# One model layer: retention, latent attention over paged cache, gated output

A Trainium2 kernel in Tile, and a series of changes to it. Each change is traced through the code, then its result is given.

The kernel first turns and normalises nine token tiles of the input: `turn_tile` transposes a tile on TensorE, and `scale_tile` writes its 128 columns (32 for the sample tile 8) of the high and low halves in `xn`. The `latents` loop walks `order`, turning and scaling tiles ahead while `latent_tile` multiplies a scaled tile by the latent weights. `beside` interleaves gate projections from the generator `fill`, drawing products in proportion to the costs that `latents` yields; each `gemm` of `fill` covers the 1056 columns in thirds of 352, with eight products per third. Paged attention, retention heads, latent-attention heads and the output projections follow. Data dependencies follow the order in which the code issues accesses to a tile, and `issue_after` adds ordering edges on one engine.

## The inputs

The reference program's inputs, by name, type and shape:

~~~text
x_prompt: float32 [1, 1024, 1024]
x_sample: float32 [8, 4, 1024]
cache_ckv: float32 [1, 640, 128, 256]
cache_krope: float32 [1, 640, 128, 64]
state_ret: float32 [1, 8, 4, 256, 512]
page_table: int32 [8, 64]
p_prompt: float32 [1, 1, 1024, 256]
p_sample: float32 [1, 8, 4, 256]
ln_w: float32 [1, 1024]
w_in: float32 [1, 1024, 9920]
q_norm_w: float32 [1, 384]
w_uq: float32 [1, 384, 1536]
kv_norm_w: float32 [1, 256]
w_ukv: float32 [1, 256, 2048]
ret_gn_w: float32 [1, 2048]
w_down_ret: float32 [1, 2048, 1024]
w_down_mla: float32 [1, 1024, 1024]
w_out: float32 [1, 1024, 1024]
w_ple_gate: float32 [1, 1024, 1024]
w_ple_proj: float32 [1, 256, 1024]
final_norm_w: float32 [1024]
~~~

## The kernel

This version passes the check below. Parts that the changes do not touch are left out, as marked.

~~~python
from contextlib import ExitStack, nullcontext
from itertools import islice
import numpy as np
import concourse.bass as bass
import concourse.tile as tile
from concourse import mybir
from concourse._compat import with_exitstack
F32 = mybir.dt.float32
F32R = mybir.dt.float32r
BF16 = mybir.dt.bfloat16
I32 = mybir.dt.int32
AF = mybir.ActivationFunctionType
ALU = mybir.AluOpType
AX = mybir.AxisListType
PSUM = bass.MemoryType.PSUM
DRAM = bass.MemoryType.DRAM
P = 128
D = 1024
SEQ = 1024
NB = 8
NS = 4
NR = NB * NS
NT = SEQ + NR
TH = NT // 3
PAST = 8192
PAGE = 128
NPG = PAST // PAGE
HR = 4
DK = 256
DV = 512
HM = 8
NOPE = 128
ROPE = 64
QL = 384
KL = 256
PLE = 256
EPS = 1e-6
MSC = float((NOPE + ROPE) ** -0.5)
NEG = -1e30
C_RQ, C_RK, C_RV, C_RG, C_LAT, C_MG, C_GA, C_GB = 0, 1024, 2048, 4096, 6144, 6848, 7872, 8896
NLAT = QL + KL + ROPE
def _log_g():
    return np.log1p(-np.exp2(-5.0 - np.arange(HR, dtype=np.float32))).astype(np.float32).astype(np.float64)
# ... lines 44 to 51 left out
def _constants():
    at, total = _layout()
    c = np.zeros((P, total), np.float64)
    def put(name, val, rows=P):
        o, w = at[name]
        c[:rows, o:o + w] = val
# ... lines 58 to 65 left out
    put("maskS", np.tile(np.concatenate([np.where(same & (rt[:, None] <= rt[None, :]), np.exp(-(rt[:, None] + 1.0) * g), 0.0) / 16
# ... lines 67 to 85 left out
    def angle(half):
        e = -(np.arange(half, dtype=np.float32) / np.float32(half))
        inv = np.power(10000.0, e.astype(np.float64)).astype(np.float32)
        return (pos[:, None] * inv[None, :]).astype(np.float32).astype(np.float64)
# ... lines 90 to 93 left out
    ropeM = np.concatenate([np.cos(am), np.sin(am)], 1).reshape(9, P, ROPE).transpose(1, 0, 2)
    f = lambda a: np.ascontiguousarray(a.astype(np.float32))
    return f(c), f(ropeR), f(ropeM)
def woven(*streams):
    live = [[g, float(total), 0.0] for g, total in streams]
    while live:
        s = min(live, key=lambda e: e[2] / e[1])
        cost = next(s[0], None)
        if cost is None:
# ... lines 103 to 106 left out
def beside(main, total, fill, budget):
    done = used = 0.0
    for cost in main:
        done += cost
        while used < budget * min(done / total, 1.0):
            cost = next(fill, None)
            if cost is None:
                budget = 0.0
                break
            used += cost
# ... lines 117 to 128 left out
def run(g):
    for _ in g:
        pass
@with_exitstack
def decode_step(ctx: ExitStack, tc: tile.TileContext, A: dict, O: dict):
    nc = tc.nc
    pe, act, dve, pool, sp = nc.tensor, nc.scalar, nc.vector, nc.gpsimd, nc.sync
    const = ctx.enter_context(tc.tile_pool(name="const", bufs=1))
    wst = ctx.enter_context(tc.tile_pool(name="wst", bufs=2))
    dram = ctx.enter_context(tc.tile_pool(name="scratch", bufs=1, space=DRAM))
    psm = ctx.enter_context(tc.tile_pool(name="psm", bufs=2, space=PSUM))
    banks = {}
    def open_banks():
        banks["x"] = ctx.enter_context(ExitStack())
        banks["pool"] = banks["x"].enter_context(tc.tile_pool(name="ps", bufs=3, space=PSUM))
    def mm():
        return psm.tile([P, 512], F32, tag="mm", name="mm", bufs=2)
    def tr():
        return banks["pool"].tile([P, 512], F32, tag="tr", name="tr", bufs=3)
    def ac():
        return banks["pool"].tile([P, 512], F32, tag="ac", name="ac", bufs=3)
    open_banks()
    def slots(pl, tag, bufs):
        return lambda name, shape=(P, NT), dt=F32R: pl.tile(list(shape), dt, tag=tag, name=name, bufs=bufs)
    def b32(ap):
        return ap.bitcast(F32)
    def hi_pool(out, src):
        return pool.tensor_scalar(out, src, 1.0, 1.0, op0=ALU.mult, op1=ALU.mult)
    def lo_of(out, src, hi):
        return dve.tensor_tensor(out=out, in0=src, in1=b32(hi), op=ALU.subtract)
    at, total = _layout()
    cst = const.tile([P, at["turn"][0]], F32, name="cst")
    def C(name, i=0, w=None, rows=P):
        o, ww = at[name]
        w = ww if w is None else w
        return cst[:rows, o + i * w:o + (i + 1) * w]
    ident = C("ident")
    ropeM = const.tile([P, 9, ROPE], F32, name="ropeM")
    nhalf = C("nhalf")
    gnw = const.tile([P, HR * DV // P], F32, name="gnw")
    lnw = const.tile([P, D // P], F32, name="lnw")
    olS = const.tile([P, HM, NR], F32, name="olS")
    gaD = [dram.tile([P, NT], F32, tag=f"ga{f}", name=f"ga{f}") for f in range(8)]
    gbD = [dram.tile([P, NT], F32, tag=f"gb{f}", name=f"gb{f}") for f in range(8)]
    mgD = [dram.tile([P, NT], F32, tag=f"mg{f}", name=f"mg{f}") for f in range(8)]
    gtD = [dram.tile([P, 4, NT], F32, tag=f"gt{h}", name=f"gt{h}") for h in range(HR)]
    goD = [dram.tile([DV // 32, 32, NT], F32, tag=f"go{h}", name=f"go{h}") for h in range(HR)]
    latD = dram.tile([NLAT // 32, 32, SEQ], F32, tag="latD", name="latD")
    xTD = dram.tile([P, 8, NT], F32, tag="xTD", name="xTD")
    pTD = dram.tile([PLE // 32, 32, NT], F32, tag="pTD", name="pTD")
    x1D = dram.tile([NT, D], F32, tag="x1D", name="x1D")
    w_in = A["w_in"][0]
    def small(pl, tag, w=1, bufs=4):
        return pl.tile([P, w], F32, tag=tag, name=tag, bufs=bufs)
    def rstd_of(pl, ss, n, scale, by=pool, w=1):
        v = small(pl, f"rs_v{w}", w, 4 if w == 1 else 2)
        by.tensor_scalar(v[:n], ss[:n], scale, EPS, op0=ALU.mult, op1=ALU.add)
        r = small(pl, f"rs_r{w}", w, 4 if w == 1 else 2)
        pool.tensor_tensor(out=r[:n], in0=v[:n], in1=nhalf[:n].to_broadcast([n, w]), op=ALU.pow)
        return r
    hi_by, in_order, staged_last, splits = [hi_pool], [False], [], []
    def stage(src, hi, lo):
        n = int(np.prod(hi.shape[1:]))
        raw = wst.tile([P, 512], F32, tag="wr", name="wr", bufs=2)[:, :n]
# ... lines 193 to 196 left out
        if in_order[0]:
            for ins in staged_last:
                tc.keep_in_program_order(ins)
    def wtiles():
        return tuple(wst.tile([P, 8, P], F32R, tag=t, name=t, bufs=2) for t in ("wh", "wl"))
    def load_w(src, nk):
        hi, lo = wtiles()
        src = src.rearrange("(k p) f -> p k f", p=P)
        for k in range(0, nk, 4):
            ks = slice(k, min(k + 4, nk))
            stage(src[:, ks], hi[:, ks], lo[:, ks])
        return hi, lo
    last_mac = []
    def mac(out, w, x, first, last):
        wh, wl = w
        xh, xl = x
        pe.matmul(out, wh, xh, start=first, stop=False)
        pe.matmul(out, wh, xl, start=False, stop=False)
        last_mac[:] = [pe.matmul(out, wl, xh, start=False, stop=last)]
        return last_mac[0]
    def gemm(w, xs, evac, nk, thirds_=range(3)):
        for j in thirds_:
            ps = mm()
            sl = slice(j * TH, (j + 1) * TH)
            for k in range(nk):
                mac(ps[:, :TH], (w[0][:, k, :], w[1][:, k, :]), (xs[k][0][:, sl], xs[k][1][:, sl]), k == 0, k == nk - 1)
                if k == nk - 1:
                    evac(j, ps[:, :TH], sl)
                yield 0.441
    xph = ctx.enter_context(ExitStack())
    xp = xph.enter_context(tc.tile_pool(name="xn", bufs=1, side="right", reuse_waits="tile"))
    xn = [tuple(xp.tile([P, NT], F32R, tag=f"x{s}{k}", name=f"x{s}{k}") for s in "hl") for k in range(8)]
    ph = ExitStack()
    p1 = ph.enter_context(tc.tile_pool(name="p1", bufs=2, reuse_waits="tile"))
    qnw = p1.tile([P, QL], F32, tag="qnw", name="qnw", bufs=1)
    kvw = p1.tile([P, KL], F32, tag="kvw", name="kvw", bufs=1)
    def rows(t):
        return P if t < 8 else NR
    def x_rows(t, cols=slice(None)):
        if t < 8:
            return A["x_prompt"][0, t * P:(t + 1) * P, cols]
        return A["x_sample"].rearrange("b t d -> (b t) d")[:, cols]
    wlat = []
    xts = {}
    def load_x(t):
        xt = p1.tile([P, D], F32, tag="xt", name="xt", bufs=4)
        sp.dma_start(xt[:rows(t)], x_rows(t))
        xts[t] = xt
    lat_raws = []
    def ask_lat(k):
        raw = p1.tile([P, NLAT], F32, tag="wlr", name="wlr", bufs=5)
        sp.dma_start(raw, w_in[k * P:(k + 1) * P, C_LAT:C_LAT + NLAT])
        lat_raws.append(raw)
    def load_lat(k):
        if k == len(lat_raws):
            ask_lat(k)
        hi, lo = (p1.tile([P, NLAT], F32R, tag=f"wl{s}{k}", name=f"wl{s}{k}", bufs=1) for s in "hl")
        raw = lat_raws[k]
        (act.copy if k in (0, 4, 6) else hi_pool)(hi, raw)
        lo_of(lo, raw, hi)
        wlat.append((hi, lo, raw))
    first_scale, last_turn = [], []
    def turn_input(t, src, dst, nf, by=act.copy):
        n = rows(t)
        turned = []
        for half in range(0, nf, 4):
            st = p1.tile([P, 4, P], F32, tag="turn", name="turn", bufs=4)
            w = min(4, nf - half)
            pt = tr()
            with tc.issue_after(first_scale[0].ins) if t == 8 else nullcontext():
                for i in range(w):
                    last_turn[:] = [pe.transpose(pt[:, i * P:i * P + n], src[:n, (half + i) * P:(half + i + 1) * P], ident[:n, :n])]
            by(st[:, :w, :n], pt[:, :w * P].rearrange("p (a b) -> p a b", a=w)[:, :, :n])
            sp.dma_start(dst[:, half:half + w, t * P:t * P + n], st[:, :w, :n])
            turned.append(st)
        return turned
    def turn_blocks(dst, st, src, t, n):
        st = st.rearrange("p (b r) -> p b r", r=32)
        dve.transpose(st[:n], src[:n].rearrange("p (b r) -> p b r", r=32))
        for a in range(0, n, 32):
            sp.dma_start(dst[:, :, t * P + a:t * P + a + 32].rearrange("b i t -> i b t"), st[a:a + 32])
    def turn_p(t):
        n = rows(t)
        pl, tp = (wst.tile([P, PLE], F32, tag="gev", name=name, bufs=2) for name in ("pl", "tp"))
        sp.dma_start(pl[:n], A["p_prompt"][0, 0, t * P:(t + 1) * P, :] if t < 8 else A["p_sample"].rearrange("l b t c -> (l b t) c"))
        turn_blocks(pTD, tp, pl, t, n)
    turned = {}
    def turn_tile(t):
        n = rows(t)
        xt = xts.pop(t)
        ss = small(p1, "ss")
        xs = p1.tile([P, D], F32, tag="xs", name="xs", bufs=1)
        act.activation(xs[:n], xt[:n], AF.Square, accum_out=ss[:n])
        r = rstd_of(p1, ss, n, 1.0 / D, dve if t == 0 else pool)
        if t == 8:
            r8 = small(p1, "r8", 1, 1)
            pool.tensor_copy(r8[:n], r[:n])
            r = r8
        turned[t] = r, turn_input(t, xt, xTD, D // P, dve.tensor_copy if t == 0 else act.copy)
    scales = {}
    def scale_of(t):
        n, r = rows(t), turned[t][0]
        scales[t] = tr()[:, :n]
        with tc.issue_after(last_mac[0].ins) if last_mac else nullcontext():
            first_scale.append(pe.matmul(scales[t], r[:n].to_broadcast([n, P]), ident[:n, :n], start=True, stop=True))
    def scale_tile(t, between=None):
        n = rows(t)
        if t not in scales:
            scale_of(t)
        (r, parts), scale = turned.pop(t), scales.pop(t)
        ys = [p1.tile([P, 4, P], F32, tag="y", name="y", bufs=2) for _ in parts]
        for y, st in zip(ys, parts):
            dve.tensor_tensor(out=y[:, :, :n], in0=st[:, :, :n], in1=scale.unsqueeze(1).to_broadcast([P, 4, n]), op=ALU.mult)
        for half, y in enumerate(ys):
            for q in range(4):
                k = half * 4 + q
                src = y[:, q, :n]
                hi = xn[k][0][:, t * P:t * P + n]
                act.activation(hi, src, AF.Copy, scale=lnw[:, k:k + 1])
                dve.scalar_tensor_tensor(out=xn[k][1][:, t * P:t * P + n], in0=src, scalar=lnw[:, k:k + 1],
                                         in1=b32(hi), op0=ALU.mult, op1=ALU.subtract)
                if between:
                    between(k)
    def rope_nat(out, z, t, n, pl, nh, tag):
        cos = ropeM[:n, t, 0:32].unsqueeze(1).to_broadcast([n, nh, 32])
        sin = ropeM[:n, t, 32:64].unsqueeze(1).to_broadcast([n, nh, 32])
        t1 = pl.tile([P, nh, 32], F32, tag=tag + "1", name=tag + "1", bufs=1)
        t2 = pl.tile([P, nh, 32], F32, tag=tag + "2", name=tag + "2", bufs=1)
# ... lines 325 to 332 left out
    lp = lph.enter_context(tc.tile_pool(name="latS", bufs=1, side="right", reuse_waits="tile"))
    latS = lp.tile([NR, NLAT], F32, name="latS")
    idx = lp.tile([P, NB * NPG // 16], I32, name="idx")
    NG = NLAT // 4
    def sample_latents(k):
        for r in range(4):
            pe.matmul(few[0][r * NR:(r + 1) * NR, :NG], few[1][:, k], wlat[k][2][:, r * NG:(r + 1) * NG], start=k == 0, stop=k == 7,
                      tile_position=(0, r * NR), skip_group_check=True)
    def latent_tile(t, steps={}, turned_={}):
        n = rows(t)
        if t < 8:
            pq, pk = ac(), ac()
            parts = ((pq, 0, QL), (pk, QL, KL + ROPE))
            for k, (ps, lo, w) in ([(k, p) for k in range(8) for p in parts] if t == 0 else [(k, p) for p in parts for k in range(8)]):
                xk = tuple(v[:, t * P:t * P + n] for v in xn[k])
                wk = tuple(v[:, lo:lo + w] for v in wlat[k][:2])
                place = lo > 0, k
                with tc.issue_after(turned_[place].ins) if place in turned_ else nullcontext():
                    ins = mac(ps[:n, :w], xk, wk, k == 0, k == 7)
                if place in steps:
                    scale_tile(steps[place])
                if t == 0 and lo:
                    with tc.issue_after(ins.ins):
                        sample_latents(k)
        else:
            raw = p1.tile([NR, NLAT], F32, tag="la", name="las", bufs=3)
            for r in range(4):
                act.activation(raw[:, r * NG:(r + 1) * NG], few[0][r * NR:(r + 1) * NR, :NG], AF.Copy)
            dve.tensor_scalar(raw, raw, few[2][:NR], None, op0=ALU.mult)
            pq, pk = raw[:, :QL], raw[:, QL:]
        la = latS if t == 8 else p1.tile([P, NLAT], F32, tag="la", name="la", bufs=3)
        cq, kv, kr = la[:n, 0:QL], la[:n, QL:QL + KL], la[:n, QL + KL:NLAT].unsqueeze(1)
        for src, dst, w, nw in ((pq[:n, :QL], cq, QL, qnw), (pk[:n, :KL], kv, KL, kvw)):
            ss = small(p1, "ss2")
            act.activation(dst, src, AF.Square, accum_out=ss[:n])
            with tc.issue_after(splits[0].ins) if t == 7 else nullcontext():
                r = rstd_of(p1, ss, n, 1.0 / w)
            dve.scalar_tensor_tensor(out=dst, in0=src, scalar=r[:n], in1=nw[:n], op0=ALU.mult, op1=ALU.mult)
        rope_nat(kr, pk[:n, KL:KL + ROPE].unsqueeze(1), t, n, p1, 1, "kro")
        if t < 8:
            sp.dma_start(O["ckv_prompt"][0, 0, t * P:(t + 1) * P, :], kv)
            sp.dma_start(O["krope_prompt"][0, 0, t * P:(t + 1) * P, :], la[:, QL + KL:])
            turn_blocks(latD, p1.tile([P, NLAT], F32, tag="lt", name="lt", bufs=2), la, t, P)
        else:
            sp.dma_start(O["ckv_sample"].rearrange("l b t c -> (l b t) c"), kv)
            sp.dma_start(O["krope_sample"].rearrange("l b t c -> (l b t) c"), la[:n, QL + KL:])
    last_store = []
    def gate_tiles(*groups, held=None, by_pool=0):
# ... lines 381 to 383 left out
        for n, (_, dst, func) in enumerate(todo):
            def store(ps, sl, dst, func, n=n):
                t = wst.tile([P, TH], F32, tag="gev", name="gev", bufs=2)
# ... lines 387 to 389 left out
                if n < by_pool:
                    with tc.issue_after(splits[n].ins) if n > 1 else nullcontext():
                        last_store[:] = [pool.dma_start(dst[:, sl], t)]
                else:
                    act.dma_start(dst[:, sl], t)
            def evac(j, ps, sl, n=n, dst=dst, func=func):
                if held is not None and n + 1 == len(todo) and j == 2:
                    held.append((store, ps, sl, dst, func))
                else:
                    store(ps, sl, dst, func)
            for i, cost in enumerate(gemm(w, xn, evac, 8)):
                if i == 3 and n + 1 < len(todo):
                    w = load_w(todo[n + 1][0], 8)
                    splits.append(staged_last[0])
                yield cost
    def chain(*gs):
        for g_ in gs:
            yield from g_
    fill = gate_tiles((C_GA, gaD, range(8), AF.Copy), (C_GB, gbD, range(8), AF.Copy),
                      (C_RG, [t[:, f, :] for t in gtD for f in range(4)], range(16), AF.Silu), (C_MG, mgD, range(5), AF.Silu), by_pool=4)
    def page_rows():
        pt_all = wst.tile([P, NB * NPG], I32, tag="wr", name="pt_all", bufs=2)
        sp.dma_start(pt_all, A["page_table"].rearrange("b n -> (b n)").unsqueeze(0).to_broadcast([P, NB * NPG]))
        yield
        own = wst.tile([P, NB * NPG], F32, tag="wr", name="own", bufs=2)
        dve.tensor_copy(own, pt_all)
        own = own.rearrange("p (i g) -> p i g", g=16)
        dve.tensor_tensor(out=own, in0=own, in1=C("page").unsqueeze(1).to_broadcast([P, NB * NPG // 16, 16]), op=ALU.mult)
        row = small(p1, "row", NB * NPG // 16, 1)
        dve.tensor_reduce(out=row, in_=own, axis=AX.X, op=ALU.add)
        dve.tensor_scalar(idx, row, C("mod"), None, op0=ALU.add)
# ... lines 421 to 430 left out
    for k in range(3, 5):
        ask_lat(k)
    load_x(2)
    turn_tile(0)
    load_lat(0)
    scale_of(0)
    turn_tile(8)
    scale_tile(0, lambda k: load_lat(k + 1) if k < 7 else None)
    order = [0, 1, 8, 2, 3, 4, 5, 6, 7]
    few = [mm(), wst.tile([P, 8, NR], F32, tag="gev", name="xS", bufs=2), turned[8][0]]
    for half, st in enumerate(turned[8][1]):
# ... lines 442 to 445 left out
    sp.dma_start(ropeM, A["ropeM"])
    turn_tile(order[1])
    scale_tile(order[1])
    def latents():
        table = page_rows()
        for n, t in enumerate(order):
            if n + 4 < 9:
                load_x(order[n + 4])
            pinned = {}
            if n == 3:
                pinned[0, 0] = last_turn[0]
            if 0 < n < 7:
                turn_tile(order[n + 2])
                pinned[(0, 4) if n == 1 else (1, 0)] = last_turn[0]
            latent_tile(t, {0: {}, 1: {(1, 2): order[3]}, 2: {}, 7: {}, 8: {}}.get(n, {(0, 4): order[min(n + 1, 8)]}), pinned)
            if n == 0:
                scale_tile(order[2])
            if n == 6:
                yield 3.0
                scale_tile(order[8])
            if n == 1:
                sp.dma_start(cst[:, head:], A["consts"][:, head:at["turn"][0]])
                sp.dma_start(gnw, A["ret_gn_w"][0].rearrange("(f p) -> p f", p=P))
            if n in (4, 6):
                next(table)
            if n == 2:
                next(fill)
            yield {6: 4.4, 8: 13.9}.get(n, 0.0)
    beside(latents(), 3 * 7.1, fill, 36)
    ph.close()
    ph = ExitStack()
    p3 = ph.enter_context(tc.tile_pool(name="p3", bufs=1, reuse_waits="tile"))
    NSEQ, NJ, NA = 4, 10, 16
    def big(name, shape, rows_=P):
        return p3.tile([rows_, *shape], F32, tag="craw", name=name, bufs=4)
    def mid(name, shape):
        return p3.tile([P, *shape], F32, tag="mid", name=name, bufs=2)
    def ring(name):
        return p3.tile([P, 4, 512], F32, tag="kt", name=name, bufs=2)
    qlT = p3.tile([P, 2, NB, 32], F32, name="qlT")
    kvST = p3.tile([P, 2, NR], F32, name="kvST")
    krST = p3.tile([ROPE, NR], F32, name="krST")
    qrT = p3.tile([ROPE, NB, 32], F32, name="qrT")
    q4D = dram.tile([P, NJ, NSEQ, 32], F32, tag="q4D", name="q4D")
    accD = [dram.tile([P, KL], F32, tag=f"accD{n}", name=f"accD{n}") for n in range(3)]
    def q4_tile():
        return p3.tile([P, NJ, NSEQ, 32], F32, tag="q4", name="q4", bufs=1)
    Q = {}
    def sample_queries():
# ... lines 495 to 504 left out
        for c in range(4):
            sp.dma_start(wq[c], A["w_uq"][0, :, c * 384:(c + 1) * 384].rearrange("(k p) f -> p k f", p=P))
        wk = room[1][:, 1152:3200].rearrange("p (c h d) -> p c h d", c=2, h=HM)
        for c in range(2):
            sp.dma_start(wk[:, c], A["w_ukv"][0, c * P:(c + 1) * P, :].rearrange("p (h d) -> p h d", h=HM)[:, :, :NOPE])
        yield 6.0
        qs = room[2][:NR, :1536].rearrange("p (h d) -> p h d", h=HM)
        qq = room[2][:, 1536:2304]
        qr = qq[:NR, :512].rearrange("p (h d) -> p h d", h=HM)
        qnT = qq[:, 512:768].rearrange("p (h r) -> p h r", h=HM)
        ps = mm()
        for k in range(3):
            for c in range(4):
                pe.matmul(ps[c * NR:(c + 1) * NR, :384], cqT[:, k, :], wq[c][:, k], start=k == 0,
                          stop=k == 2, tile_position=(0, c * NR), skip_group_check=True)
        yield 2.0
        for c in range(4):
# ... lines 522 to 532 left out
        for h in range(HM):
            pt = tr()
            for c in range(2):
                pe.transpose(pt[:, c * P:(c + 1) * P], wk[:, c, h, :], ident)
            (act.copy if h % 2 else dve.tensor_copy)(wkT[:, h, :], pt[:, :KL])
            yield 0.5
        pl = mm()
        for c in range(2):
            for h in range(HM):
                o = (c * HM + h) * NR
                pe.matmul(pl[:, o:o + NR], wkT[:, h, c * P:(c + 1) * P], qnT[:, h, :], start=True, stop=True)
            dve.tensor_copy(qlT[:, c].rearrange("p b (h t) -> p h b t", t=NS),
                            pl[:, c * HM * NR:(c + 1) * HM * NR].rearrange("p (h b t) -> p h b t", h=HM, b=NB))
# ... lines 546 to 556 left out
        for n in range(5):
            px = tr()
            for i in range(2):
                j = 2 * n + i
                o = px[:, i * 256:(i + 1) * 256]
                if j < 8:
                    pe.matmul(o, sel[:, j % 4], qlT[:, j // 4].rearrange("p b r -> p (b r)"), start=True, stop=True)
                else:
                    pe.matmul(o, sel[:ROPE, i], qrT.rearrange("p b r -> p (b r)"), start=True, stop=True)
            src = px.rearrange("p (i g s r) -> p i g s r", i=2, g=2, s=NSEQ)
            dve.tensor_copy(q4[:, 2 * n:2 * n + 2], src[:, :, 0])
# ... lines 568 to 575 left out
    def gather(b, jj, c, r):
        at_ = b * (NPG // NA) + jj
        off = bass.IndirectOffsetOnAxis(ap=idx[:, at_:at_ + 1], axis=0)
        first = {0: splits[2], 1: last_store[0]}.get(at_ % (NPG // NA) if b < 2 else None)
        with tc.issue_after(first.ins) if first else nullcontext():
            pool.indirect_dma_start(out=r, out_offset=None, in_=rows_r, in_offset=off)
        pool.indirect_dma_start(out=c, out_offset=None, in_=rows_c, in_offset=off)
    def new_tokens(g):
        H = P // 2
        st = {}
        acc = st["acc"] = p3.tile([P, KL], F32, tag="acc", name="acc", bufs=2)
        l = st["l"] = p3.tile([P, 1], F32, tag="l", name="l", bufs=2)
        nm = st["nm"] = p3.tile([P, 1], F32, tag="nm", name="nm", bufs=4)
        with tc.issue_after(splits[2].ins) if g < 2 else nullcontext():
            for x, val in ((acc, 0.0), (l, 0.0), (nm, -NEG)):
                pool.memset(x[H:], val)
        sc = xb()
        rows2 = slice(2 * g, 2 * g + 2)
        for c in range(2):
            pe.matmul(sc[:H, :NR], qlT[:, c, rows2, :].rearrange("p b r -> p (b r)"), kvST[:, c, :], start=c == 0, stop=False)
        pe.matmul(sc[:H, :NR], qrT[:, rows2, :].rearrange("p b r -> p (b r)"), krST, start=False, stop=True)
        yield 0.5
        pn = p3.tile([P, NR], F32, tag="pn", name="pn", bufs=1)[:H]
        o = at["new"][0] + NR - 8 - 8 * g
        dve.tensor_tensor(out=pn, in0=sc[:H, :NR], in1=cst[:H, o:o + NR], op=ALU.add)
        dve.tensor_reduce(out=nm[:H], in_=pn, axis=AX.X, op=ALU.max, negate=True)
        act.activation(pn, pn, AF.Exp, bias=nm[:H], accum_out=l[:H])
        yield 2.0
        pt = xb()
        pe.transpose(pt[:NR, :H], pn, ident[:H, :H])
        pnT = p3.tile([NR, P], F32, tag="pnT", name="pnT", bufs=1)
        dve.tensor_copy(pnT[:, :H], pt[:NR, :H])
        yield 2.0
        pv = xb()
        pe.matmul(pv[:H, :KL], pnT[:, :H], latS[:, QL:QL + KL], start=True, stop=True)
        act.copy(acc[:H], pv[:H, :KL])
        yield 1.0
        return st
    def past_keys(g, jj, st):
        rr = [p3.tile([P, NA * ROPE], F32, tag="rr", name="rraw", bufs=2) for _ in range(2)]
# ... lines 616 to 621 left out
        sc = psg.tile([P, 4, 512], F32, tag="sc", name="sc", bufs=1)
        steps = [8, *range(0, 8, 2)]
        for n, j in enumerate(steps):
            kt = ring("kt")
            for i in range(2):
# ... lines 627 to 629 left out
            for q in range(4):
                qs_ = slice(32 * q, 32 * q + 32)
                for v in range(4):
                    pe.matmul(sc[32 * v:32 * v + 32, q, :], Q["q4"][qs_, j + v // 2, 2 * (g % 2) + v % 2, :], kt[qs_, v, :], start=n == 0,
                              stop=n == NJ // 2 - 1, tile_position=(32 * q, 32 * v), skip_group_check=True)
            if n + 1 < len(steps):
                yield 2.5
        sums = mid("sums", (4, 8, 32))
        acc, l, nm = st["acc"], st["l"], st["nm"]
        nm2 = p3.tile([P, 1], F32, tag="nm", name="nm", bufs=4)
        for half in range(2):
# ... lines 641 to 643 left out
            act.copy(out, odd)
            dve.tensor_tensor_reduce(out=out, in0=even, in1=out, scale=-1.0, scalar=nm[hs], op0=ALU.add, op1=ALU.min, accum_out=nm2[hs])
        st["nm"] = nm2
        pr = mid("pr", (8, 4, 32))
        lb = p3.tile([P, 1], F32, tag="lb", name="lb", bufs=2)
        act.activation(pr.rearrange("p n q x -> p q n x"), sums, AF.Exp, scale=-1.0, bias=nm2, accum_out=lb)
        corr = p3.tile([P, 1], F32, tag="corr", name="corr", bufs=2)
# ... lines 651 to 661 left out
        for n in range(8):
            for v in range(4):
                pe.matmul(pv[32 * v:32 * v + 32, :KL], pT[:, n, 32 * v:32 * v + 32], keys[v % 2][:, 8 * (v // 2) + n, :], start=n == 0,
                          stop=n == 7, tile_position=(0, 32 * v), skip_group_check=True)
        dve.scalar_tensor_tensor(out=acc, in0=acc, scalar=corr, in1=pv[:, :KL], op0=ALU.mult, op1=ALU.add)
        yield 1.0
    def ended(g, st):
        acc, l, nm = st["acc"], st["l"], st["nm"]
        def other(x):
            y = p3.tile([P, 1], F32, tag="other", name="other", bufs=2)
            for o in (0, 64):
                dve.tensor_copy(y[o:o + 64], x[64 - o:128 - o])
            return y
        m2 = p3.tile([P, 1], F32, tag="m2", name="m2", bufs=1)
        dve.tensor_tensor(out=m2, in0=nm, in1=other(nm), op=ALU.min)
        w = p3.tile([P, 1], F32, tag="w", name="w", bufs=1)
        act.activation(w, nm, AF.Exp, scale=-1.0, bias=m2)
# ... lines 679 to 686 left out
    def page_attention():
# ... lines 688 to 703 left out
        for g, out in enumerate((*outs, last)):
            pt = xb()
            for c in range(2):
                pe.matmul(pt[:, c * 64:(c + 1) * 64], out[:, c * P:(c + 1) * P], both, start=True, stop=True)
            for c in range(2):
                dve.tensor_copy(olT[:, c, :, 2 * g:2 * g + 2, :], pt[:, c * 64:(c + 1) * 64].rearrange("p (b h t) -> p h b t", b=2, h=HM))
# ... lines 710 to 723 left out
    psg = gph.enter_context(tc.tile_pool(name="psg", bufs=1, space=PSUM, reuse_waits="tile"))
    def xb():
        return psg.tile([P, 512], F32, tag="x", name="x", bufs=2)
# ... lines 727 to 733 left out
    qk8 = qph.enter_context(tc.tile_pool(name="qk8", bufs=1, reuse_waits="tile"))
    qkA, qkB = slots(qk8, "qkA", 4), slots(qk8, "qkB", 4)
    ph = ExitStack()
    p4 = ph.enter_context(tc.tile_pool(name="p4", bufs=1, reuse_waits="tile"))
    turn = p4.tile([P, P], F32, name="turn")
    sp.dma_start(turn, A["consts"][:, at["turn"][0]:])
    xS = p4.tile([P, 8, NR], F32, name="xS")
    for k in range(8):
        pool.tensor_tensor(out=xS[:, k], in0=b32(xn[k][0][:, SEQ:]), in1=b32(xn[k][1][:, SEQ:]), op=ALU.add)
    vs = p4.tile([P, DV], F32, name="vs")
    pool.memset(vs, 0.0)
    tok = slots(p4, "tok", 4)
    cosR, sinR = (p4.tile([P, NT], F32, tag=n, name=n) for n in ("cosR", "sinR"))
# ... lines 747 to 750 left out
    kD = [dram.tile([2 * P, SEQ], F32, tag=f"kD{i}", name=f"kD{i}") for i in range(2)]
    def head_qk(h, X):
        cols = [col + h * DK + m * P for col in (C_RQ, C_RK) for m in range(2)]
        ws = []
        def ask():
            if cols:
                col = cols.pop(0)
                ws.append(load_w(w_in[:, col:col + P], 8))
        ask()
        for name in "qk":
            dst = X[name] = [tok(f"{name}{m}", dt=F32) for m in range(2)]
            def first(j, ps, sl, dst=dst):
                act.copy(dst[0][:, sl], ps)
            def second(j, ps, sl, dst=dst, name=name):
                x = wst.tile([P, TH], F32, tag="gev", name="rx", bufs=2)
# ... lines 766 to 768 left out
                t = [p4.tile([P, TH], F32, tag=f"rt{i}", name=f"rt{i}", bufs=1) for i in range(2)]
# ... lines 770 to 775 left out
                if name == "k":
                    n = min(TH, SEQ - j * TH)
                    ts = slice(j * TH, j * TH + n)
                    def keep(n=n, ts=ts):
                        kb = p4.tile([P, 2, TH], F32, tag="qc", name="kb", bufs=1)[:, :, :n]
                        for m in range(2):
                            dve.transpose(kb[:, m].rearrange("p (b r) -> p b r", r=32), dst[m][:, ts].rearrange("p (b r) -> p b r", r=32))
                        sp.dma_start(kD[h % 2][:, ts].rearrange("(m p) t -> p m t", p=P), kb)
                    if h and j == 1:
                        kept.append(keep)
                    else:
# ... lines 787 to 792 left out
            own = X[name + "S"] = p4.tile([P, 2, NR], F32, tag=name + "S", name=name + "S", bufs=2)
            for m in range(2):
                pool.tensor_copy(own[:, m], dst[m][:, SEQ:])
    def head_w(h, X):
        parts = [[sl_("wv", (P, 2, DV)) for _ in range(4)] for sl_ in (qkA, qkB)]
        X["W"] = [tuple(part[k // 2][:, k % 2, :] for part in parts) for k in range(8)]
        for k in range(8):
            stage(w_in[k * P:(k + 1) * P, C_RV + h * DV:C_RV + (h + 1) * DV], *X["W"][k])
            yield 1.0
    def values_of(c, X, V):
        ps = mm()
        for k in range(8):
            mac(ps, tuple(x[:, c * P:(c + 1) * P] for x in xn[k]), X["W"][k], k == 0, k == 7)
            if k < 7:
                yield 0.69
# ... lines 808 to 812 left out
    def group_norm(po, n, qd, qd2):
# ... lines 814 to 816 left out
        aggregate = dve.bn_aggr(out=mv[:n], in_=st6[:n])
        with tc.issue_after(aggregate.ins):
            while kept:
                kept.pop()()
# ... lines 821 to 828 left out
        on = p4.tile([P, DV], F32, tag="row", name="on", bufs=2)
# ... lines 830 to 832 left out
    def turn_out(h, on, n, t0, room=(p4, "g", 3)):
        st = room[0].tile([P, DV], F32, tag=room[1], name="g", bufs=room[2]).rearrange("p (b r) -> p b r", r=32)
        dve.transpose(st, on.rearrange("p (b r) -> p b r", r=32))
        turned_out.append((h, st, n, t0))
# ... lines 837 to 845 left out
    def pair(name, w, bufs, rows_=P):
        return tuple(p4.tile([rows_, w], F32R, tag=name + s, name=name + s, bufs=bufs) for s in "hl")
    def prompt_chunks(h, X):
        q, k = X["q"], X["k"]
        V = {}
        gC = float(np.exp(P * lg[h]))
        S = p4.tile([P, 2 * DV], F32, tag="S", name="S", bufs=1)
        T = {}
        kd = C("kd", h, 1)
        def front(c):
# ... lines 856 to 860 left out
            sm = p4.tile([P, P], F32, tag="smr", name="smr", bufs=1)
# ... lines 862 to 877 left out
        def back(c, parts):
            sl = slice(c * P, (c + 1) * P)
            smh, sml, kh, kl = parts
            vh, vl = V.pop(c)
            old = T.get("S")
            for m in range(2):
                ms, vs = slice(m * P, (m + 1) * P), slice(m * DV, (m + 1) * DV)
# ... lines 885 to 891 left out
            if c:
                qc = p4.tile([P, 2, TH], F32R, tag="qc", name="qc", bufs=1)
# ... lines 894 to 899 left out
            if c < 7:
                Sh, Sl = T["S"] = tuple(p4.tile([P, 2 * DV], F32R, tag="st", name=f"St{n}", bufs=4) for n in "hl")
# ... lines 902 to 916 left out
            if h + 1 == HR and c >= 6:
                store_out(sp)
        def ahead(u):
            for cost in u:
                if cost is None:
                    return
                yield cost
# ... lines 924 to 966 left out
    def states(h, i, m):
        pairs = []
        for half in range(2):
            if h + 1 == HR and i:
                st = tok("st", (P, 2, DV), F32)
            else:
                st = p4.tile([P, 2, DV], F32, tag="st", name="st", bufs=4)
# ... lines 974 to 976 left out
    def sample_weights(h, k):
        raw = p4.tile([P, DV], F32, tag="vn" + "hl"[k % 2], name="wvS", bufs=2)
        sp.dma_start(raw, w_in[k * P:(k + 1) * P, C_RV + h * DV:C_RV + (h + 1) * DV])
        return raw
    def two_weights(h, k, tag):
        raw = p4.tile([P, 2, DV], F32, tag=tag, name="wvS2")
        sp.dma_start(raw, w_in[k * P:(k + 2) * P, C_RV + h * DV:C_RV + (h + 1) * DV].rearrange("(s p) e -> p s e", p=P))
        return [raw[:, i, :] for i in range(2)]
    def sample_state(h, X):
# ... lines 986 to 988 left out
        ks = p4.tile([P, 2, 4, 4, 8], F32, tag="knh", name="ks", bufs=2)
# ... lines 990 to 994 left out
        kt = p4.tile([P, DK], F32, tag="knl", name="kt", bufs=2)
        act.activation(kt, pt[:, :DK], AF.Copy, scale=C("kdS", h, 1))
        ks = p4.tile([P, 2, 4, NR], F32, tag="knh", name="ks2", bufs=2)
# ... lines 998 to 1002 left out
        sm = p4.tile([P, 4, NR], F32, tag="smr", name="sms", bufs=1)
# ... lines 1004 to 1006 left out
        qm = p4.tile([P, 2, 4, 2, 32], F32, tag="row", name="qm", bufs=2)
# ... lines 1008 to 1027 left out
        vr, vst = (p4.tile([P, DV], F32R, tag="vnh", name=n, bufs=2) for n in ("vr", "vst"))
        dve.tensor_copy(vr, pt)
        dve.scalar_tensor_tensor(out=vst, in0=b32(vr), scalar=C("minus", 1, 1), in1=pt, op0=ALU.mult, op1=ALU.add)
        kr = p4.tile([P, DK], F32R, tag="knl", name="kr", bufs=2)
# ... lines 1032 to 1034 left out
        for i in range(2):
            kxs.append(p4.tile([P, DK], F32R, tag="knh", name="kx", bufs=2))
# ... lines 1037 to 1069 left out
    HB = 4
    def rope_weights(h0):
# ... lines 1072 to 1075 left out
        for k in range(3):
            if k % 2 == 0:
                raws_ = wst.tile([P, 2, HB, ROPE], F32, tag="wr", name="wr", bufs=2)
# ... lines 1079 to 1084 left out
    def head_in(h, X):
        return woven((head_qk(h, X), 42.3), (head_w(h, X), 8.0))
    X, first_w = {}, []
    run(head_in(0, X))
    for h in range(HR):
# ... lines 1090 to 1103 left out
            def early(cost):
                first_w.extend(rope_weights(0))
                yield cost
# ... lines 1107 to 1110 left out
        X = nxt
# ... lines 1112 to 1115 left out
    ot = slots(mph.enter_context(tc.tile_pool(name="mla", bufs=1, side="right", reuse_waits="tile")), "ot", HM)
# ... lines 1117 to 1119 left out
    latp = latph.enter_context(tc.tile_pool(name="lat", bufs=1, side="right", reuse_waits="tile"))
    wide = latp.tile([P, 9 * NT], F32R, name="wide")
    p5 = ph.enter_context(tc.tile_pool(name="p5", bufs=1, reuse_waits="tile"))
# ... lines 1123 to 1125 left out
    def split(raw, hi, lo):
        act.copy(hi, raw)
        lo_of(lo, raw, hi)
        return hi, lo
    def split_evac(hi, lo, ps):
        act.copy(hi, ps)
        lo_of(lo, ps, hi)
    def split_scaled(hi, lo, ps):
        act.activation(hi, ps, AF.Copy, scale=MSC)
        dve.scalar_tensor_tensor(out=lo, in0=ps, scalar=MSC, in1=b32(hi), op0=ALU.mult, op1=ALU.subtract)
    LAT0 = 9 * NT - 8 * SEQ
    def lat_room(n):
        return wide[:, LAT0 + n * SEQ:LAT0 + (n + 1) * SEQ]
    def room_of(n):
        return wide[:, n * NT:(n + 1) * NT]
    krA, krB = (p5.tile([P, SEQ], F32R, name=n) for n in ("krA", "krB"))
    lat = [(lat_room(2 * i), lat_room(2 * i + 1)) for i in range(4)]
    lat.append((p5.tile([P, SEQ], F32R, name="lh4"), lat_room(-1)))
# ... lines 1144 to 1152 left out
    def rope_keys():
        for u in range(2):
            us = slice(u * 512, (u + 1) * 512)
            split(krT[:, us], krA[:, us], krB[:, us])
            yield 0.1
# ... lines 1158 to 1167 left out
    def rope_queries(h0, X):
        qrN = X["qrN"] = p5.tile([P, 8, HB * ROPE], F32, tag="qrN", name="qrN", bufs=1)
# ... lines 1170 to 1178 left out
    def project(h, name, src, xs):
        X = Xs[h]
# ... lines 1181 to 1192 left out
    def queries(h):
        return project(h, "q", A["w_uq"][0, :, h * 192:h * 192 + NOPE], cqn)
    def nope_keys(h):
        return project(h, "k", A["w_ukv"][0, :, h * 256:h * 256 + NOPE], ckvn)
    def values(h):
        X = Xs[h]
# ... lines 1199 to 1215 left out
    def turn_queries(h):
        X = Xs[h]
        X["qr"] = [p5.tile([P, SEQ], F32R, tag="qr", name="qr", bufs=2) for _ in range(2)]
# ... lines 1219 to 1241 left out
    def probabilities(h, i):
        X, V = Xs[h], Xs[h - h % 2]
# ... lines 1244 to 1246 left out
        W = (i + 1) * P
# ... lines 1248 to 1265 left out
        if h + 1 < HM:
            p_ = p5.tile([P, SEQ], F32, tag="pr", name="pr", bufs=3)
# ... lines 1268 to 1281 left out
    def attend(h, m, last):
        if len(mla) == h:
            mla.append(ot("mla", dt=F32))
        V = Xs[h - h % 2]
# ... lines 1286 to 1292 left out
        def transposed(j):
# ... lines 1294 to 1297 left out
            t = p5.tile([P, 2, 512], F32R, tag="pth", name="pth", bufs=2)
# ... lines 1299 to 1326 left out
    def split_head(h):
        ml.append((room_of((2, 3, 4, 5, 7, 8, 0)[h]), ot("ml") if h else room_of(6)))
        for j in range(3):
            sl = slice(j * TH, (j + 1) * TH)
            split(*(v[:, sl] for v in (mla[h], *ml[h])))
# ... lines 1332 to 1340 left out
    M = []
# ... lines 1342 to 1344 left out
    for h in range(HM):
# ... lines 1346 to 1353 left out
        def fill_up(share):
            nonlocal owed
            owed += share * (15.5 if h % 2 else 6.5) / 4.0
            while owed > 0.0:
                owed -= next(ahead, 1e9)
        for n, m in enumerate((3, 2, 0, 1) if h else (0, 3, 2, 1)):
            more = 2.2 if n == 0 and h == 0 else 0.6 if h == 0 else 1.0
            if h + 1 == HM and n:
                next(opening)
            back = waiting.pop(0) if waiting and (h + 1 < HM or n != 1) else iter(())
            unit = attend(h, m, n == 3)
            next(unit)
# ... lines 1366 to 1387 left out
    pz = ph.enter_context(tc.tile_pool(name="pz", bufs=1, reuse_waits="tile"))
# ... lines 1389 to 1396 left out
    def split_gated(hi, lo, g):
        for j in range(3):
            sl = slice(j * TH, (j + 1) * TH)
            split(g[:, sl], hi[:, sl], lo[:, sl])
        return hi, lo
    def load_gated(f, pl):
        lo, g = gated(f, pl)
        return split_gated(pl("gh"), lo, g)
    def gate(src, f):
        t = w4("gate", dt=F32)
        sp.dma_start(t, src[f])
        act.activation(t, t, AF.Sigmoid)
        return t
    def x_transposed(f):
        xT = w4("xT", dt=F32)
        sp.dma_start(xT, xTD[:, f, :])
        return xT
# ... lines 1414 to 1430 left out
    xr_ = slots(rph.enter_context(tc.tile_pool(name="x2", bufs=1, side="right", reuse_waits="tile")), "x2", 17)
    gx[7] = split_gated(xr_("gh"), *gx[7])
    merged, nxt = [], []
    for half in range(2):
        for f in range(8):
# ... lines 1436 to 1439 left out
            def evac(j, ps, sl, f=f, ga=ga, half=half):
                t = wst.tile([P, TH], F32, tag="gev", name="mev", bufs=2)
# ... lines 1442 to 1452 left out
    HF = D // 2
    x1, W, WP = [], {}, {}
    def raw_weight(name, H, k):
        raw = xs_("raw", (P, 2, HF), F32)
        for s in range(2):
            sp.dma_start(raw[:, s], A[name][0, (k + s) * P:(k + s + 1) * P, H * HF:(H + 1) * HF])
        return raw
# ... lines 1460 to 1468 left out
    def gate_weight(H, k, rooms=None):
        split_weight(W, H, k, raw_weight("w_ple_gate", H, k), rooms)
    def tokens(T):
        return slice(T * P, (T + 1) * P)
    def residual(T):
        X1[T] = xs_("xy", (P, D), F32)
        sp.dma_start(X1[T], x1D[tokens(T), :])
# ... lines 1476 to 1489 left out
    def out_raws(f):
        raws = [wst.tile([P, 4, P], F32, tag="wr", name="wr", bufs=2) for _ in range(2)]
        for n, raw in enumerate(raws):
            sp.dma_start(raw, A["w_out"][0, n * 512:(n + 1) * 512, f * P:(f + 1) * P].rearrange("(k p) f -> p k f", p=P))
        return raws
# ... lines 1495 to 1503 left out
    for f in range(8):
# ... lines 1505 to 1507 left out
        def evac(j, ps, sl, f=f, hi=hi, lo=lo, xT=xT):
            t = wst.tile([P, TH], F32, tag="gev", name="x1", bufs=2)
# ... lines 1510 to 1533 left out
    def gate_products(T, H, cols=slice(0, HF)):
        n = cols.stop - cols.start
        ps = pgs[T, H, cols.start] = mm()
        for k in range(8):
            mac(ps[:, :n], tuple(v[:, tokens(T)] for v in x1[k]), tuple(v[:, cols] for v in W[H, k]), k == 0, k == 7)
    def proj_products(T, H):
        ps = pps[T, H] = ac()
        for k in range(2):
            mac(ps, tuple(v[:, k] for v in PT[T]), WP[H, k], k == 0, k == 1)
# ... lines 1543 to 1557 left out
    def root(ss, n):
        v, of, r = small(pz, "v", 1, 2), small(pz, "of", 4, 2), small(pz, "r", 1, 2)
        dve.tensor_tensor_reduce(out=of[:, :n], in0=ss, in1=fours[:, :n], scale=1.0 / D, scalar=EPS, op0=ALU.mult, op1=ALU.add, accum_out=v)
        pool.tensor_tensor(out=r, in0=v, in1=nhalf, op=ALU.pow)
        return r
# ... lines 1563 to 1572 left out
    fours = pz.tile([P, 4], F32, name="fours")
    pool.memset(fours, 1.0)
    fnw = w4("fnw", (P, D), F32)
    Y = {}
# ... lines 1577 to 1597 left out
    def sample_load():
        if len(raws) < len(pieces):
            H, name, k = pieces[len(raws)]
            src = A["w_ple_gate" if name == "g" else "w_ple_proj"][0, k * P:(k + 1) * P, H * HF:(H + 1) * HF]
            raw = wst.tile([P, 512], F32, tag="wr", name="wr", bufs=2)
# ... lines 1603 to 1669 left out
_INS = ["x_prompt", "x_sample", "cache_ckv", "cache_krope", "state_ret", "page_table", "p_prompt", "p_sample", "ln_w", "w_in",
        "q_norm_w", "w_uq", "kv_norm_w", "w_ukv", "ret_gn_w", "w_down_ret", "w_down_mla", "w_out", "w_ple_gate", "w_ple_proj",
        "final_norm_w"]
_OUTS = [("y_prompt", (1, SEQ, D)), ("y_sample", (NB, NS, D)), ("ckv_prompt", (1, 1, SEQ, KL)), ("krope_prompt", (1, 1, SEQ, ROPE)),
         ("ret_prompt", (1, 1, HR, DK, DV)), ("ckv_sample", (1, NB, NS, KL)), ("krope_sample", (1, NB, NS, ROPE)),
         ("ret_sample", (1, NB, HR, DK, DV))]
def build(nc, arrays, **kw):
    A = {n: nc.dram_tensor(f"in_{n}_dram", a.shape, mybir.dt.from_np(a.dtype), kind="ExternalInput").ap() for n, a in arrays.items()}
    O = {n: nc.dram_tensor(f"out_{n}_dram", s, F32, kind="ExternalOutput").ap() for n, s in _OUTS}
    with tile.TileContext(nc) as tc:
        decode_step(tc, A, O, **kw)
def operands(inputs):
    arrays = {n: np.ascontiguousarray(inputs[n]) for n in _INS}
    arrays["consts"], arrays["ropeR"], arrays["ropeM"] = _constants()
    return arrays
# ... lines 1685 to 1693 left out
~~~

## The check

Each version is built for the chip and then run in the instruction-level simulator with its race detector on. The run must end, and the outputs must be finite and agree with the reference within bounds. A version can fail by a data race (a PSUM bank conflict among them), a semaphore race, a deadlock, NaN or inf, wrong values, a read of memory that it has not written, or a refusal by the build. The simulator fills memory that was never written with NaN and refuses most reads of bytes that still belong to an earlier tile. Tile gives a tile its slot at its first write; tiles of one tag take their slots in the order in which the code first writes them, while other ready work may be reordered; a deadlock over slots is found when the kernel is built.

## Change 1, to the kernel above

~~~diff
--- before.py
+++ after.py
@@ -338,7 +338,7 @@
         for r in range(4):
             pe.matmul(few[0][r * NR:(r + 1) * NR, :NG], few[1][:, k], wlat[k][2][:, r * NG:(r + 1) * NG], start=k == 0, stop=k == 7,
                       tile_position=(0, r * NR), skip_group_check=True)
-    def latent_tile(t, steps={}, turned_={}):
+    def latent_tile(t, halfway=None):
         n = rows(t)
         if t < 8:
             pq, pk = ac(), ac()
@@ -346,11 +346,9 @@
             for k, (ps, lo, w) in ([(k, p) for k in range(8) for p in parts] if t == 0 else [(k, p) for p in parts for k in range(8)]):
                 xk = tuple(v[:, t * P:t * P + n] for v in xn[k])
                 wk = tuple(v[:, lo:lo + w] for v in wlat[k][:2])
-                place = lo > 0, k
-                with tc.issue_after(turned_[place].ins) if place in turned_ else nullcontext():
-                    ins = mac(ps[:n, :w], xk, wk, k == 0, k == 7)
-                if place in steps:
-                    scale_tile(steps[place])
+                ins = mac(ps[:n, :w], xk, wk, k == 0, k == 7)
+                if halfway and lo == 0 and k == 4:
+                    halfway()
                 if t == 0 and lo:
                     with tc.issue_after(ins.ins):
                         sample_latents(k)
@@ -451,13 +449,10 @@
         for n, t in enumerate(order):
             if n + 4 < 9:
                 load_x(order[n + 4])
-            pinned = {}
-            if n == 3:
-                pinned[0, 0] = last_turn[0]
             if 0 < n < 7:
                 turn_tile(order[n + 2])
-                pinned[(0, 4) if n == 1 else (1, 0)] = last_turn[0]
-            latent_tile(t, {0: {}, 1: {(1, 2): order[3]}, 2: {}, 7: {}, 8: {}}.get(n, {(0, 4): order[min(n + 1, 8)]}), pinned)
+            ahead = {0: None, 1: 3, 2: None, 7: None, 8: None}.get(n, n + 1)
+            latent_tile(t, ahead and (lambda: scale_tile(order[ahead])))
             if n == 0:
                 scale_tile(order[2])
             if n == 6:
~~~

The change replaces the `steps` and `turned_` tables of `latent_tile` with one `halfway` callback after the fifth `pq` product, and drops the `issue_after` pins on `last_turn`. Two things are to be checked: whether each `scale_tile` call still follows its tile's `turn_tile` and precedes every reader of its `xn` columns, and whether the unpinned `tr`, `ac` and `turn` tiles always get slots without a circular wait.

`order` is `[0, 1, 8, 2, 3, 4, 5, 6, 7]`. Tiles 0 and 1 are turned and scaled before the loop; tile 8 is turned there and scaled in pass 0. Passes 1 to 6 turn `order[n + 2]`. Pass 1 scales `order[3]`, passes 3 to 6 scale `order[4]` to `order[7]`, and pass 6 ends with `order[8]`. Each call follows its turn and precedes its own `latent_tile`. At `yield 3.0`, `beside` draws 12 products (36·3/21.3 = 5.07, at 0.441 each). They read columns below 704, tiles 0 to 5. All later draws follow `scale_tile(order[8])`.

`turn` has four slots and a turn takes two. When pass 4 turns tile 5, tiles 3 and 4 have taken all four, but pass 3 has already read tile 3's pair; passes 5 and 6 reuse the pairs scaled in passes 4 and 5. `scales[0]` holds one `tr` slot while tile 8 turns, leaving two of three. `pq` and `pk` use two of three `ac` slots and are read inside their `latent_tile`. Every wait for these slots, and every remaining `issue_after` edge here, points backward in the code, so no circle closes.

Verdict: it passes the check.

Result: the version passed the check.

## Change 2, on top of change 1

~~~diff
--- before.py
+++ after.py
@@ -429,10 +429,23 @@
     for k in range(3, 5):
         ask_lat(k)
     load_x(2)
+    zero = p1.tile([P, NLAT], F32, tag="la", name="zero", bufs=3)
+    dve.memset(zero[:, :256], 0.0)
+    none = mm()
+    def idle(n):
+        for _ in range(n):
+            ins = pe.matmul(none[:, :256], zero[:, :P], zero[:, :256], start=True, stop=True)
+        return ins.ins
+    idle(4)
     turn_tile(0)
     load_lat(0)
-    scale_of(0)
+    with tc.issue_after(last_turn[0].ins):
+        ins = idle(3)
+    with tc.issue_after(ins):
+        scale_of(0)
     turn_tile(8)
+    with tc.issue_after(last_turn[0].ins):
+        last_mac[:] = [pe.matmul(none[:, :256], zero[:, :P], zero[:, :256], start=True, stop=True) for _ in range(2)][1:]
     scale_tile(0, lambda k: load_lat(k + 1) if k < 7 else None)
     order = [0, 1, 8, 2, 3, 4, 5, 6, 7]
     few = [mm(), wst.tile([P, 8, NR], F32, tag="gev", name="xS", bufs=2), turned[8][0]]
@@ -451,13 +464,10 @@
                 load_x(order[n + 4])
             if 0 < n < 7:
                 turn_tile(order[n + 2])
-            ahead = {0: None, 1: 3, 2: None, 7: None, 8: None}.get(n, n + 1)
+            ahead = {0: None, 1: 3, 2: None, 8: None}.get(n, n + 1)
             latent_tile(t, ahead and (lambda: scale_tile(order[ahead])))
             if n == 0:
                 scale_tile(order[2])
-            if n == 6:
-                yield 3.0
-                scale_tile(order[8])
             if n == 1:
                 sp.dma_start(cst[:, head:], A["consts"][:, head:at["turn"][0]])
                 sp.dma_start(gnw, A["ret_gn_w"][0].rearrange("(f p) -> p f", p=P))
@@ -465,7 +475,7 @@
                 next(table)
             if n == 2:
                 next(fill)
-            yield {6: 4.4, 8: 13.9}.get(n, 0.0)
+            yield {6: 7.4, 8: 13.9}.get(n, 0.0)
     beside(latents(), 3 * 7.1, fill, 36)
     ph.close()
     ph = ExitStack()
~~~

The change adds matmuls on a zeroed `la` tile around the first turns, moves `scale_tile(order[8])` into the pass at `n == 7`, and merges two yields into 7.4. Two things are to be checked: whether the `issue_after` edges and the `none` and `zero` slots form no circular wait, and whether `scale_tile(order[8])` writes its `xn` columns before any `fill` matmul that reads them.

`zero` takes one of three `la` slots, and its memset covers columns 0 to 255, all that the added matmuls read. `none` takes one of two `mm` slots and `few[0]` the other. Both added tiles are last used by the pair of matmuls before `scale_tile(0, ...)`, so later tiles wait only on earlier work. `idle(3)` follows tile 0's last transpose, `scale_of(0)` follows `idle(3)`, tile 8's transposes follow `first_scale[0]`, and the pair follows tile 8's last transpose. Every edge points backward, so no circle forms.

Pass 6 now yields 7.4 at once. `beside` draws while `used` is below 36·7.4/21.3 = 12.51, which takes 29 products at 0.441. `gemm` issues eight per third, so the 17th is `j` = 2, `k` = 0, reading columns 704 to 1055 of `xn[0][0]`, the tile `xh0`.

Token tile 7 owns columns 896 to 1023. Its only `scale_tile` now runs from `halfway` in pass 7, after these matmuls, so no dependency holds them behind that write. The matmul on `xh0` reads columns that nothing has written.

Verdict: it reads memory that it has not written, or goes out of bounds.

Result: the version read memory that it had not written, or went out of bounds.

~~~text
RuntimeError: Attempt to read data for sbuf tensor xh0_113 (id: 11) accessed memory that's partially uninitialized
~~~

## Change 3, on top of change 1

~~~diff
--- before.py
+++ after.py
@@ -465,7 +465,7 @@
                 next(table)
             if n == 2:
                 next(fill)
-            yield {6: 4.4, 8: 13.9}.get(n, 0.0)
+            yield {6: 7.4, 8: 13.9}.get(n, 0.0)
     beside(latents(), 3 * 7.1, fill, 36)
     ph.close()
     ph = ExitStack()
~~~

The change raises the cost yielded at the end of the `n == 6` pass from 4.4 to 7.4, leaving the earlier `yield 3.0` and everything else alone. Two things are to be checked: whether every `fill` matmul that `beside` draws at that yield reads only `xn` columns already written, and whether `splits` and `last_store` hold the entries that `latent_tile` and `gather` index.

At `yield 3.0` `done` is 3.0, and `beside` draws until `used` reaches 36·3/21.3 = 5.07: 12 products at 0.441. They cover `j` = 0 and four products of `j` = 1, so they read columns 0 to 703, tiles 0 to 5, all scaled by pass 5. Then `scale_tile(order[8])` writes columns 896 to 1023, the last ones missing. Only after it does the changed yield raise `done` to 10.4, giving a limit of 17.58 and 40 draws. The 17th product overall, the first to read columns 704 to 1055, therefore comes after every column is written.

`splits` gains an entry at the fourth product of each 24-product gate tile but the last. Before pass 8 there have been 40 products, so `splits[0]` exists for `latent_tile(7)`. The last yield makes `done` 24.3, but `min(done / total, 1.0)` caps the limit at 36: 82 draws, 82 products. Product 52 appends the entry for gate tile 2 and product 76 the one for tile 3, each ahead of that tile's first store. Hence `splits[2]` and `last_store[0]` are set for `gather`.

Verdict: it passes the check.

Result: the version passed the check.

## Change 4, on top of change 1

~~~diff
--- before.py
+++ after.py
@@ -451,13 +451,10 @@
                 load_x(order[n + 4])
             if 0 < n < 7:
                 turn_tile(order[n + 2])
-            ahead = {0: None, 1: 3, 2: None, 7: None, 8: None}.get(n, n + 1)
+            ahead = {0: None, 1: 3, 2: None, 8: None}.get(n, n + 1)
             latent_tile(t, ahead and (lambda: scale_tile(order[ahead])))
             if n == 0:
                 scale_tile(order[2])
-            if n == 6:
-                yield 3.0
-                scale_tile(order[8])
             if n == 1:
                 sp.dma_start(cst[:, head:], A["consts"][:, head:at["turn"][0]])
                 sp.dma_start(gnw, A["ret_gn_w"][0].rearrange("(f p) -> p f", p=P))
~~~

The change moves `scale_tile(order[8])` from the end of the `n == 6` pass into `latent_tile` at `n == 7`, and removes the `yield 3.0` before it. Two things are to be checked: whether the `fill` matmuls drawn at the 4.4 yield read only `xn` columns already written, and whether the smaller yielded total still leaves `splits[2]` and `last_store[0]` set for `gather`.

After this change pass 6 yields only 4.4. `beside` draws while `used` is below 36·4.4/21.3 = 7.44: 17 products at 0.441 each. `gemm` spends eight on columns 0 to 351 and eight on 352 to 703. Product 17 is `j` = 2, `k` = 0, and `mac` first reads `xn[0][0]`, named `xh0`, over columns 704 to 1055.

Columns 896 to 1023 belong to token tile 7, which is `order[8]`. Its `scale_tile` is now called by `halfway` in pass 7, and by the end of pass 6 only tiles 0 to 6 and 8 have been scaled. The matmul stands before the write in the code, so nothing makes it wait.

For the second place, `done` ends at 18.3, a limit of 30.93 and 71 draws, 71 products in all. That completes two gate tiles and all but one product of the third; their fourth products, 4, 28 and 52, append three entries, so `splits[2]` and `last_store[0]` are set. That place holds, but product 17 has already read the part of `xh0` that was not yet written.

Verdict: it reads memory that it has not written, or goes out of bounds.

Result: the version read memory that it had not written, or went out of bounds.

~~~text
RuntimeError: Attempt to read data for sbuf tensor xh0_113 (id: 11) accessed memory that's partially uninitialized
~~~

## Change 5, on top of change 1

~~~diff
--- before.py
+++ after.py
@@ -429,10 +429,23 @@
     for k in range(3, 5):
         ask_lat(k)
     load_x(2)
+    zero = p1.tile([P, NLAT], F32, tag="la", name="zero", bufs=3)
+    dve.memset(zero[:, :256], 0.0)
+    none = mm()
+    def idle(n):
+        for _ in range(n):
+            ins = pe.matmul(none[:, :256], zero[:, :P], zero[:, :256], start=True, stop=True)
+        return ins.ins
+    idle(4)
     turn_tile(0)
     load_lat(0)
-    scale_of(0)
+    with tc.issue_after(last_turn[0].ins):
+        ins = idle(3)
+    with tc.issue_after(ins):
+        scale_of(0)
     turn_tile(8)
+    with tc.issue_after(last_turn[0].ins):
+        last_mac[:] = [pe.matmul(none[:, :256], zero[:, :P], zero[:, :256], start=True, stop=True) for _ in range(2)][1:]
     scale_tile(0, lambda k: load_lat(k + 1) if k < 7 else None)
     order = [0, 1, 8, 2, 3, 4, 5, 6, 7]
     few = [mm(), wst.tile([P, 8, NR], F32, tag="gev", name="xS", bufs=2), turned[8][0]]
@@ -455,9 +468,6 @@
             latent_tile(t, ahead and (lambda: scale_tile(order[ahead])))
             if n == 0:
                 scale_tile(order[2])
-            if n == 6:
-                yield 3.0
-                scale_tile(order[8])
             if n == 1:
                 sp.dma_start(cst[:, head:], A["consts"][:, head:at["turn"][0]])
                 sp.dma_start(gnw, A["ret_gn_w"][0].rearrange("(f p) -> p f", p=P))
~~~

The change adds matmuls on a zeroed `la` tile around the first turns and removes the `n == 6` block with its `yield 3.0` and `scale_tile(order[8])`, keeping the `ahead` table. Two things are to be checked: whether every tile in `order` gets a `scale_tile` call before its `xn` columns are read, and whether the `issue_after` edges and the `none` and `zero` slots form no circular wait.

`scale_tile` is called for tiles 0 and 1 before the loop, for `order[2]` in pass 0, for `order[3]` in pass 1 and for `order[4]` to `order[7]` in passes 3 to 6. The table keeps `7: None, 8: None`, and the call for `order[8]`, token tile 7, stood in the removed block. Pass 6 still turns that tile, but no printed line now writes columns 896 to 1023 of `xn`.

The first reader in code order is `fill`. The 4.4 of pass 6 allows 36·4.4/21.3 = 7.44, which takes 17 draws at 0.441, 17 products. Product 17 is `j` = 2, `k` = 0 and reads columns 704 to 1055 of `xh0`, including the unwritten 128. `latent_tile(7)` in pass 8 would read the same gap, but it stands later.

The other place is sound. `none` and `few[0]` fill the two `mm` slots, `zero` takes one of three `la` slots, both added tiles end with the pair before `scale_tile(0, ...)`, and each `issue_after` edge points to an earlier instruction. What remains is the read of unwritten columns in `xh0`.

Verdict: it reads memory that it has not written, or goes out of bounds.

Result: the version read memory that it had not written, or went out of bounds.

~~~text
RuntimeError: Attempt to read data for sbuf tensor xh0_113 (id: 11) accessed memory that's partially uninitialized
~~~
